# A change to a kernel

A Trainium2 kernel in raw Bass. Each change is traced through the code before it is run; then its result is given, and at the end why.

## The inputs

From the reference program:

~~~python
D_MODEL = 1024
BATCH = 1
SEQ = 512
DEPTH = 1
NSA_HEADS = 8
NSA_KV_GROUPS = 2
NSA_HEAD_DIM = 64
CMP_LEN = 32
CMP_STRIDE = 16
CMP_HIDDEN = 128
SLC_LEN = 64
N_SELECT = 16
WINDOW = 512
Q_BLOCK = 128
FORCE_SCORE = 1e4
HGRN_HEADS = 4
HGRN_KEY_DIM = 128
HGRN_VAL_DIM = 128
HGRN_CHUNK = 64
D_FF = -(-8 * D_MODEL // (3 * 256)) * 256
RMS_EPS = 1e-6
NSA_WIDTH = NSA_HEADS * NSA_HEAD_DIM
NSA_KV_WIDTH = NSA_KV_GROUPS * NSA_HEAD_DIM
HGRN_KEY_WIDTH = HGRN_HEADS * HGRN_KEY_DIM
HGRN_VAL_WIDTH = HGRN_HEADS * HGRN_VAL_DIM
MIX_WIDTH = NSA_WIDTH + HGRN_VAL_WIDTH
IN_SIZES = (NSA_WIDTH,) + (NSA_KV_WIDTH,) * 6 + (3 * NSA_HEADS, HGRN_KEY_WIDTH, HGRN_KEY_WIDTH, HGRN_VAL_WIDTH, HGRN_VAL_WIDTH)
IN_WIDTH = sum(IN_SIZES)
DEPTH_2 = 2
HEAD_DIM = 64
ROPE_THETA = 10000.0
BLOCK = 128
NORM_EPS = 1e-6
NEG_INF = -1e30
DA_HEADS = D_MODEL // (2 * HEAD_DIM)
DA_QK = DA_HEADS * 2 * HEAD_DIM
DA_V = DA_HEADS * 2 * HEAD_DIM
WINDOW_2 = 128
SW_HEADS = D_MODEL // HEAD_DIM
def setup_inputs(seed=0):
    out = dict(first_inputs(seed))
    for name, value in second_inputs(seed + 1).items():
        if name != "x":
            out[name + "_2"] = value
    return out
def setup_inputs(seed=0):
    import zlib
    import numpy as np
    out = dict(_drawn_inputs(seed))
    spreads = {}
    factors = {'norm_mix': 2.956,
     'q_norm': 8.0,
     'k_norm': 8.0,
     'hgrn_o_norm': 5.601,
     'norm_ffn': 3.302,
     'attn_norm_2': 3.063,
     'ffn_norm_2': 3.749,
     'da_q_norm_2': 6.359,
     'da_k_norm_2': 6.313,
     'da_subln_2': 4.28,
     'kv_norm_2': 8.0,
     'k_norm_2': 8.0,
     'sw_q_norm_2': 8.0,
     'sw_sinks_2': 195.788}
    for name, (base, spread) in spreads.items():
        noise = np.random.default_rng([zlib.crc32(name.encode()), seed]).standard_normal(out[name].shape)
        drawn = base * np.exp(spread * noise) if base else spread * noise
        out[name] = jnp.asarray(drawn.astype(out[name].dtype))
    for name, factor in factors.items():
        out[name] = (out[name] * factor).astype(out[name].dtype)
    return out
~~~

## The kernel

This version passes the check below. Parts that the changes do not touch are left out, as marked.

~~~python
from contextlib import ExitStack
import numpy as np
import concourse.bass as bass
from concourse import mybir
F = mybir.dt.float32
R = mybir.dt.float32r
BF = mybir.dt.bfloat16
I32 = mybir.dt.int32
U8 = mybir.dt.uint8
ALU = mybir.AluOpType
ACT = mybir.ActivationFunctionType
AX = mybir.AxisListType
T = 512
EPS = 1e-6
NSA_PER_PROJ, HGRN_PER_NSA, PROJ_PER_DA, PROJ_PER_SW = 1.3, 0.65, 1.2, 0.25
# ... lines 16 to 30 stand in the diff
        self.name, self.u0, self.n, self.x, self.ready, self.banks = name, u0, n, x, ready, banks
        self.kt, self.k0, self.m0, self.ncols, self.per = kt, k0, m0, ncols, per
# ... lines 33 to 72 left out
def plan(ST, n_units):
    P, work, waiting, split = [], [], [], set()
    held = {"dense": 0, "ar": 0}
    done = set()
    def put(*s):
        P.append(s)
        done.add(s)
        if s[0] == "lo" and s[2] == 1:
            split.add(s[1])
# ... lines 82 to 84 left out
    def later(n, fn):
        waiting.append([n, fn])
# ... lines 87 to 98 left out
    def drive(a, b, ratio, gate=lambda: True):
        acc, left = 0.0, True
        while step(a):
            acc += ratio
            while acc >= 1:
                acc -= 1
                if left and gate():
                    left = step(b)
                else:
                    tick()
    def need_unit(u):
        while u not in split:
            put(*work.pop(0))
    def fm(st, evac, lead=1, operand=None):
        st, m = ST[st], 0
        while m < st.n:
# ... lines 115 to 120 left out
            for k in range(st.kt):
                for q in range(g):
                    if operand:
                        operand(k)
# ... lines 125 to 130 stand in the diff
                    yield
            m += g
    def tm(st, evac):
        st = ST[st]
        for ul in range(8 // st.per):
            u = st.u0 + ul
            need_unit(u)
# ... lines 138 to 143 stand in the diff
                tick()
# ... lines 145 to 150 left out
    def qk_norm(st, m, rope):
        put("qsq", st, m)
# ... lines 153 to 160 stand in the diff
            later(10, lambda: put("lazy", lazy))
    def pipeline(name, n):
        for t in range(n + 4):
            for kind, lag in ORDER:
# ... lines 165 to 176 stand in the diff
                        def finish(hd=hd):
                            put("hst", "d", hd)
                            put("om", "do", hd)
                        later(2, finish)
                    if kind == "vl" and name == "s" and s % 8 == 7:
                        put("omc", "so", s // 8)
# ... lines 183 to 189 stand in the diff
                flush()
# ... lines 191 to 227 left out
    prj = fm("in", evac_in, lead=3)
# ... lines 229 to 238 left out
        for kv in range(2):
# ... lines 240 to 265 left out
    att = first_mixer()
    prj = tm("hv", lambda i: put("e_hv", i))
# ... lines 268 to 276 left out
    prj = fm("h3", lambda m: now("e_h", m))
# ... lines 278 to 325 left out
    prj = second_mixer()
# ... lines 327 to 332 left out
    def ffn(f, nxt, lazy):
        for part, n in enumerate(PARTS):
# ... lines 335 to 338 left out
            drain(fm(f"{f}d{part}", lambda m, st=f"{f}d{part}", last=last: residual(st, m, nxt if last else None, lazy),
# ... lines 340 to 342 left out
    drain(tm("dv0", lambda i: put("e_dv", i)))
    drain(tm("dv1", lambda i: put("e_dv", 4 + i)))
    def evac_qk(m):
        cur[0] = m + 1
        qk_norm("qk", m, True)
    state["att"] = pipeline("d", 32)
    state["first_over"] = False
# ... lines 350 to 356 stand in the diff
    put("ns")
    for m in range(8):
        later(14 + 3 * m, lambda m=m: put("xq", m))
    def evac_sq(m):
        cur[0] = m + 1
        qk_norm("sq", m, True)
    drain(fm("ks", lambda m: qk_norm("ks", m, True), lead=2))
    drain(tm("vs", lambda i: put("e_vs", i)))
    flush()
    over[0], cur[0] = 0, 0
# ... lines 367 to 375 left out
class Engine:
    def __init__(self, e, chain):
        self.e, self.chain, self.n, self.had = e, chain, 0, {}
    def wait_ge(self, sem, value):
        if value > self.had.get(id(sem), 0):
            self.e.wait_ge(sem, value)
            self.had[id(sem)] = value
    def then(self, ins):
        self.n += 1
        ins.then_inc(self.chain, 1)
    def settle(self):
        self.wait_ge(self.chain, self.n)
NAMES = (
# ... lines 389 to 400 stand in the diff
    def sbt(name, cols, dt=F):
        return ctx.enter_context(nc.sbuf_tensor(name, [128, cols], dt))
    with ctx:
        XT = sbt("XT", 8 * T)
        hx_only = ExitStack()
        HH = hx_only.enter_context(nc.sbuf_tensor("HH", [128, 8 * T], R))
# ... lines 407 to 415 stand in the diff
        GP = sbt("GP", G_N)
        RC = sbt("RC", T)
        RSN = sbt("RSN", T)
# ... lines 419 to 431 stand in the diff
        bank = [ctx.enter_context(nc.psum_tensor(f"bank{i}", [128, 512], F))[:, :] for i in range(8)]
        S = {name: ctx.enter_context(nc.semaphore("s_" + name)) for name in NAMES}
        def cut(t, n, w=T):
            return [t[:, k * w:(k + 1) * w] for k in range(n)]
# ... lines 436 to 454 stand in the diff
            return P1[:, a * T:a * T + n]
# ... lines 456 to 460 left out
        w1 = [p1(16, 4 * T), p1(20, 4 * T)]
        xc = [p1(32, T), p1(33, T)]
# ... lines 463 to 465 left out
        W2, KC, KCT = P1[:, 37 * T:37 * T + 128], P1[:, 37 * T + 128:37 * T + 192], P1[:, 37 * T + 192:37 * T + 320]
        HG = P1[:, 38 * T:38 * T + 256]
        GT = P1[:, 38 * T + 256:38 * T + 352]
        ra, rk, ri = pb[0:3]
        e2 = [pb[3]] + [CF[:, C_RM:C_RM + T]] * 5
# ... lines 471 to 484 stand in the diff
        gq8 = [LBT[:, 32:33], LBT[:, 33:34], LBT[:, 34:35]]
        scb = [bank[4], bank[5], bank[2]]
        ptb, ob, nb = bank[6], bank[7], bank[3]
        ST, n_units = stages()
        PLAN = plan(ST, n_units)
        units = []
# ... lines 491 to 505 left out
        OP = {f"h{v}": 8 * v for v in range(10)}
        FF = {"f1": 0, "f2": 68, "f3": 136}
        FA = {"f1": 0, "f2": 22, "f3": 44}
        NM = {"in": -2, "qk": 6, "ks": 22, "sq": 24}
        SC = {"n": 0, "d": 64, "s": 128}
# ... lines 511 to 513 left out
        OUT = {n: n + "_o" for n in ("in", "vg", "hv", "h3", "wo", "qk", "do", "ks", "vs", "sq", "so")}
# ... lines 515 to 536 left out
        def out_of(st):
            if st[0] == "f":
                return "ff_o", FF[st[0:2]]
            return OUT[st], 0
        def unit_of(st, m):
# ... lines 542 to 555 stand in the diff
            load_x(0)
            load_x(1)
            load(0)
            load(1)
            for m in range(2, 8):
                load_x(m)
            e.dma_start(CF[:, :], D["c_f"]).then_inc(S["cf"], 16)
# ... lines 563 to 574 stand in the diff
            p.wait_ge(S["outs"], 8 * 16)
        @block.tensor
        def _(e):
            p = Engine(e, None)
            nb_free, ar_free, ar_n = [None], [("h3_o", 11), ("h3_o", 12)], [0]
            def norm_bank(sem, value):
                if nb_free[0]:
                    p.wait_ge(S[nb_free[0][0]], nb_free[0][1])
                nb_free[0] = (sem, value)
            def ar_bank(sem, value):
# ... lines 585 to 587 left out
                ar_free[k] = (sem, value)
                return bank[k]
# ... lines 590 to 596 stand in the diff
                    b = bank[st.banks[i]][:, 0:st.ncols]
                    if k == 0 and name in ("hv", "dv1") and i == 3:
                        norm_bank(*(("hv_o", 4) if name == "hv" else ("dv_o", 8)))
                    elif k == 0 and PRE.get((name, i)):
                        p.wait_ge(S[PRE[name, i][0]], PRE[name, i][1])
                    p.wait_ge(S["op"], OP[st.ready] + k + 1)
                    c, tok = kk * st.ncols, slice(i * 128, (i + 1) * 128)
                    x_h, x_l = hi[st.x][k][:, tok], lo[st.x][k][:, tok]
                    w_h, w_l = w_h[:, c:c + st.ncols], w_l[:, c:c + st.ncols]
# ... lines 606 to 629 left out
                w_h, w_l = w_h[:, k * 128:(k + 1) * 128], w_l[:, k * 128:(k + 1) * 128]
# ... lines 631 to 635 left out
            def lazy(j):
# ... lines 637 to 639 left out
                e.matmul(nb, ones, ACC[:, :], start=True, stop=True).then_inc(S["lz_a"], 1)
# ... lines 641 to 645 left out
            def qst(st, m):
                g = NM[st] + m
# ... lines 648 to 658 stand in the diff
                if kv == 0:
                    p.wait_ge(S["vg_o"], 1)
                else:
                    p.wait_ge(S["c_ge"], 4)
# ... lines 663 to 665 left out
                if q == 3:
                    done.then_inc(S["c_hid"], 1)
            def c_k1(g):
# ... lines 669 to 691 left out
            def c_sc(i):
# ... lines 693 to 699 left out
                for h in range(8):
                    rows = slice(64 * (h % 2), 64 * (h % 2) + 64)
# ... lines 702 to 705 left out
            def c_tp(i):
# ... lines 707 to 710 left out
                    p.wait_ge(S["c_pt"], i)
# ... lines 712 to 718 stand in the diff
                elif s < 64:
                    first = (("c_m", 8), ("c_m", 8), ("hv_o", 3))[s]
                    p.wait_ge(S[first[0]], first[1])
                elif s < 128:
                    p.wait_ge(S["dv_o"], {4: 1, 5: 2, 2: 7}[(4, 5, 2)[s % 3]])
                else:
                    p.wait_ge(S["vs_o"], 2)
# ... lines 726 to 731 stand in the diff
                if a == "n":
                    h, b, i = nsa(n)
                    rows = slice(64 * (h % 2), 64 * (h % 2) + 64)
                    p.wait_ge(S["in_o"], 4 + h // 2 + 1)
                    p.wait_ge(S["kt"], 4 * (b + 1))
                    scores(n, qtt[h // 2][rows, i * 128:(i + 1) * 128], ktt[b][h // 4][rows, 0:(i + 1) * 128],
# ... lines 738 to 756 stand in the diff
                if g == 0:
                    p.wait_ge(S["c_pt"], 4)
                elif a != "n" and n == 0:
                    p.wait_ge(S["dv_o" if a == "d" else "vs_o"], 3)
                p.wait_ge(S["tc"], g)
                if a == "n":
                    src, blocks = p_n[n % 4], range(n % 4 + 1)
                elif a == "d":
                    src, blocks = p_d[2 * n % 6], range(n % 4 + 1)
                else:
                    src, blocks = p_s[n % 4], (0, 1) if n % 4 else (1,)
# ... lines 768 to 846 left out
            def ob0(h):
# ... lines 848 to 851 left out
                e.matmul(nb[:, 0:128], HV[:, h * 128:(h + 1) * 128], at[:, 0:128], start=True, stop=False,
                         skip_group_check=True)
            def ov(h, n):
                at, s = hx[4 * (h % 2) + 3], hx[12 + (3 * h + n - 1) % 2]
# ... lines 856 to 860 left out
                done.then_inc(S["hg_ov"], 1)
            def hst(a, h):
# ... lines 863 to 866 left out
                else:
# ... lines 868 to 874 stand in the diff
                if name in steps:
                    steps[name](*at)
        @block.scalar
        def _(e):
            p = Engine(e, S["a_chain"])
            sq_free = [None]
            def square_slot(sem, value):
                if sq_free[0]:
                    p.wait_ge(S[sq_free[0][0]], sq_free[0][1])
                sq_free[0] = (sem, value)
            def table(name):
# ... lines 886 to 895 stand in the diff
                    p.wait_ge(S["st_acc"], m - 3)
                e.activation(tmp[m % 4], xt[m], ACT.Square).then_inc(S["st_sq"], 1)
            def res(st, m, nxt):
                if not nxt:
                    return
                sem, base = out_of(st)
                g = {"h2": 8, "h3": 16, "h5": 24, "h6": 32, "h9": 40}[nxt] + m
                p.wait_ge(S[sem], base + ST[st].m0 + m + 1)
                p.wait_ge(S["st_acc"], g)
                e.activation(sqb[0], xt[m], ACT.Square).then_inc(S["st_sq"], 1)
            def lazy(j):
# ... lines 907 to 910 left out
                e.activation(RST[:, :], s, ACT.Exp, scale=-0.5).then_inc(S["lz_rst"], 1)
                p.wait_ge(S["lz_pe"], j + 1)
                e.activation(c, nb[:, 0:8:2], ACT.Ln, bias=eps, scale=1.0 / 1024).then_inc(S["lz_ln"], 1)
                p.wait_ge(S["lz_ln"], j + 1)
# ... lines 915 to 921 stand in the diff
                table("natural_log_exp_and_others")
            def qsq(st, m):
                g = NM[st] + m
                p.wait_ge(S["unit"], unit_of(st, m))
                square_slot("nm_st", g + 1)
                b = ST[st].banks[m % len(ST[st].banks)]
                e.activation(sqb[1], bank[b], ACT.Square).then_inc(S["nm_sq"], 1)
            def qst(st, m):
                g = NM[st] + m
                r = tmp[m % 2]
                p.wait_ge(S["nm_nr"], g + 1)
                p.then(e.activation(r, r, ACT.Ln))
                p.settle()
                e.activation(r, r, ACT.Exp, scale=-0.5).then_inc(S["nm_rs"], 1)
                if st == "in" and m < 4:
                    p.wait_ge(S["in_o"], m + 1)
                    for k in range(4):
# ... lines 939 to 953 stand in the diff
                e.activation(g, g, ACT.Exp, scale=-1.0).then_inc(S["gt_a"], 1)
            def c_ge(kv):
                p.wait_ge(S["c_hid"], kv + 1)
                p.wait_ge(S["zeros"], 4)
                if kv:
                    p.wait_ge(S["c_kmm"], 2)
                for r in range(4):
                    e.activation(HG.rearrange("p (g r n) -> p g r n", g=2, r=4)[:, :, r, 0:31],
                                 bank[4][:, 0:62].rearrange("p (g n) -> p g n", g=2),
                                 ACT.Gelu_apprx_tanh).then_inc(S["c_ge"], 1)
                if kv == 0:
                    table("natural_log_exp_and_others")
            def c_k1(g):
# ... lines 967 to 1019 left out
            def tn(a, n):
# ... lines 1021 to 1025 left out
                e.activation(pts[g % 2][:, 0:w], ptb[:, 0:w], ACT.Copy).then_inc(S["tc"], 1)
            def vl(a, n):
                if a == "n" and n % 16 == 15:
                    p.wait_ge(S["vl"], n + 1)
# ... lines 1030 to 1036 stand in the diff
            def om(st, k):
                if st == "do":
                    p.wait_ge(S["hn"], HN["d"] + k + 1)
# ... lines 1040 to 1046 stand in the diff
                operand_hi("h1", "a", k, OM[:, k * T:(k + 1) * T] if k < 4 else h3[k])
            def bounds():
# ... lines 1049 to 1053 left out
            def e_h(m):
                src = tmp[m % 4] if m >= 4 else h3[m]
# ... lines 1056 to 1101 left out
            def e_gu(f, part, m):
# ... lines 1103 to 1108 left out
                else:
                    x_ = ST[f"{f}d{part}"].x
                    p.wait_ge(S["ff_y"], g + 1)
# ... lines 1112 to 1118 stand in the diff
            for name, *at in PLAN:
                if name in steps:
                    steps[name](*at)
        @block.vector
        def _(e):
            p = Engine(e, S["v_chain"])
# ... lines 1125 to 1131 stand in the diff
                p.wait_ge(S["gp"], 16)
                p.wait_ge(S["unit"], FREE.get(v, 0))
                p.then(e.tensor_scalar(h, xt[m], g, None, ALU.mult))
                p.settle()
                e.scalar_tensor_tensor(lo[x_][m], xt[m], g, h.bitcast(F), ALU.mult, ALU.subtract).then_inc(S["op"], 1)
# ... lines 1137 to 1145 left out
                    e.tensor_scalar(LBT[:, 32 + k:33 + k], GP[:, c:c + 1], f, None, ALU.mult).then_inc(S["gain"], 1)
            def res(st, m, nxt):
                b = bank[ST[st].banks[(ST[st].m0 + m) % len(ST[st].banks)]]
                sem, base = out_of(st)
# ... lines 1150 to 1185 left out
                e.tensor_scalar(ra, ra, -pi, pi, ALU.max, ALU.min).then_inc(S["rope_v"], 1)
# ... lines 1187 to 1190 left out
            def qst(st, m):
# ... lines 1192 to 1198 left out
                e.scalar_tensor_tensor(r, nb, 1.0 / 64, e2[0 if st == "in" else 1], ALU.mult,
                                       ALU.add).then_inc(S["nm_nr"], 1)
                p.wait_ge(S["nm_rs"], g + 1)
                p.wait_ge(S["gain"], 5)
                if st == "in":
                    gc, dst = (GP[:, G_KS + m - 2:G_KS + m - 1], tmp[2 + m % 2]) if m < 4 else (gq8[0], qtt[m - 4])
                elif st == "qk":
                    gc, dst = GP[:, G_DK:G_DK + 1] if m % 2 else gq8[1], tmp[2 + m % 2]
# ... lines 1207 to 1228 stand in the diff
                else:
                    p.wait_ge(S["unit"], ST[st].u0 + 8 // ST[st].per)
                p.wait_ge(S["lz_c"], n)
                return bank[ST[st].banks[i]], LBT[:, 24 + i:25 + i]
            def e_vg(i):
                b, r_ = token_rows("vg", i, 1)
                g = GT[:, i * 24:(i + 1) * 24]
                p.wait_ge(S["zeros"], 4)
# ... lines 1237 to 1243 left out
            def e_hv(i):
                b, r_ = token_rows("hv", i, 1)
                p.wait_ge(S["c_hid"], 2)
                e.tensor_scalar(HV[:, i * T:(i + 1) * T], b, r_, None, ALU.mult).then_inc(S["hv_o"], 1)
            def e_dv(j):
                b, r_ = token_rows("dv0" if j < 4 else "dv1", j % 4, 3)
                c = j % 4 * 1024 + j // 4 * 512
# ... lines 1251 to 1257 stand in the diff
                src = xc[kv][64 * g:64 * g + 64, :].rearrange("p (n l) -> p l n", l=16)
                p.wait_ge(S["in_o"], kv + 1)
                p.wait_ge(S["c_hid"], kv)
# ... lines 1261 to 1265 left out
            def c_k1(g):
# ... lines 1267 to 1354 left out
            def operand_lo(v, x_, k, src):
                p.wait_ge(S["oph"], {"h1": 0, "h4": 8, "h8": 16}[v] + k + 1)
                e.tensor_tensor(lo[x_][k], src, hi[x_][k].bitcast(F), ALU.subtract).then_inc(S["op"], 1)
            def om(st, k):
# ... lines 1359 to 1365 stand in the diff
                l0, l1 = GP[:, G_LB:G_LB + 4], GP[:, G_LB + 4:G_LB + 8]
                p.then(e.tensor_tensor(LBT[:, 0:4], l0, l1, ALU.max))
                p.settle()
                e.tensor_tensor(LBT[:, 4:8], l0, LBT[:, 0:4], ALU.subtract)
                e.tensor_tensor(LBT[:, 8:12], l1, LBT[:, 0:4], ALU.subtract).then_inc(S["lb_v"], 1)
# ... lines 1371 to 1469 left out
                    e.tensor_tensor(dst, dst, h3[h + 8], ALU.mult).then_inc(S["hg_mix"], 1)
            def e_gu(f, part, m):
# ... lines 1472 to 1474 left out
                p.wait_ge(S["unit"], unit_of(f"{f}g{part}", m))
# ... lines 1476 to 1479 left out
                else:
                    x_ = ST[f"{f}d{part}"].x
                    p.wait_ge(S["ff_up"], g + 1)
                    e.tensor_tensor(s, b, s, ALU.mult).then_inc(S["ff_o"], 1)
# ... lines 1484 to 1490 stand in the diff
            for name, *at in PLAN:
                if name in steps:
                    steps[name](*at)
        @block.gpsimd
        def _(e):
            p = Engine(e, S["g_chain"])
            def accumulate(g):
                src = tmp[g % 4] if g < 8 else sqb[0]
# ... lines 1499 to 1510 left out
            def consts():
                p.wait_ge(S["cii"], 16)
                e.tensor_copy(CI[:, :], p1(8, 1024)).then_inc(S["ci"], 1)
                p.wait_ge(S["ci"], 1)
                e.memset(VP, 0.0).then_inc(S["zeros"], 1)
                e.memset(VC, 0.0).then_inc(S["zeros"], 1)
                e.memset(KC, 0.0).then_inc(S["zeros"], 1)
                e.memset(HG, 0.0).then_inc(S["zeros"], 1)
            def qst(st, m):
                if st == "in":
# ... lines 1521 to 1542 stand in the diff
                v, b3, q3 = [a.rearrange("p (n c) -> p n c", c=2 * m) for a in (hx[8 + d % 3], bc, q)]
# ... lines 1544 to 1546 left out
                if m < 64:
                    e.tensor_tensor(v[:, :, m:2 * m], b3[:, :, m:2 * m], edge, ALU.subtract).then_inc(S["hg_sp"], 1)
# ... lines 1549 to 1565 left out
            steps = {"x": x, "res": res, "consts": consts, "qst": qst, "zero": zero, "dec": dec, "wh0": wh0,
# ... lines 1567 to 1570 left out
def constants():
    p = np.arange(128)
    cf = np.zeros((128, C_N), np.float32)
# ... lines 1574 to 1584 stand in the diff
        cf[:, C_MC + 32 * i:C_MC + 32 * i + 32] = np.where(end[None, :] <= t[:, None], 0.0, -1e30)
        cf[:, C_MC + 32 * i + 31] = -1e30
        cf[:, C_VA + i] = t >= 31
# ... lines 1588 to 1592 left out
    cb = np.zeros((128, 640), np.float32)
# ... lines 1594 to 1599 left out
    ci = np.zeros((128, 8 * 128), np.float32)
# ... lines 1601 to 1605 left out
def kernel(**inputs):
# ... lines 1607 to 1616 left out
    cf, cb, ci = constants()
# ... lines 1618 to 1623 left out
    D = {"c_f": cf, "c_b": cb.astype(ml_dtypes.bfloat16), "c_i": ci}
# ... lines 1625 to 1637 left out
    qk = np.stack([qkv[:, 0:1024].reshape(1024, 8, 128), qkv[:, 1024:2048].reshape(1024, 8, 128)], 2)
# ... lines 1639 to 1652 left out
    def line(v):
        return np.broadcast_to(v.reshape(1, -1), (128, v.size))
    lb = a["hgrn_lb_logits"].reshape(2, 4, 128).transpose(2, 0, 1).reshape(128, 8)
    pk = [np.concatenate([a[n][0].T, a[n][0].T], 0) for n in ("cmp_pos_k", "cmp_pos_v")]
    D["gp"] = np.concatenate([
        g8(a["norm_mix"][0]), g8(a["norm_ffn"][0]), g8(a["attn_norm_2"][0]), g8(a["attn_norm_2"][1]),
        g8(a["ffn_norm_2"][0]), g8(a["ffn_norm_2"][1]), g8(a["kv_norm_2"]),
# ... lines 1660 to 1666 stand in the diff
        v = np.ascontiguousarray(v)
        arrays["in_" + name] = v
        aps[name] = nc.dram_tensor("in_" + name, v.shape, mybir.dt.from_np(v.dtype), kind="ExternalInput").ap()
# ... lines 1670 to 1674 left out
~~~

## The check

Each version is built for the chip and then run in the instruction-level simulator with its race detector on. The run must end, and the outputs must be finite and agree with the reference within bounds. A version can fail by a data race, a semaphore race, a deadlock, NaN or inf, wrong values, a read of memory that it has not written, or a refusal by the build. The simulator fills memory that was never written with NaN and refuses most reads of bytes that still belong to an earlier tile.

## Change 1, to the kernel above

~~~diff
--- before.py
+++ after.py
@@ -16,15 +16,15 @@
 DA_LEAD, SW_LEAD = 64, 20
 PARTS = (8, 8, 6)
 CH = 1024
-NRAW, NW = 2, 4
+NR, NW = 5, 4
 AHEAD = 8
 ORDER = (("tn", 3), ("sc", 0), ("wt", 1), ("vl", 4))
-C_ID, C_BO, C_ON, C_PM, C_MC, C_VA, C_INV, C_EPS, C_HPI, C_RM = 0, 128, 256, 384, 512, 640, 644, 645, 646, 704
-C_N = 704 + 512
+C_ID, C_BO, C_ON, C_MC, C_VA, C_INV, C_EPS, C_HPI, C_SG, C_RM = 0, 128, 256, 384, 512, 516, 517, 518, 519, 576
+C_N = 576 + 512
 G_MIX, G_FFN, G_AT0, G_AT1, G_F0, G_F1, G_KV = 0, 8, 16, 24, 32, 40, 48
 G_Q, G_KS, G_KW, G_DQ, G_DK, G_SUB, G_SQ, G_SK, G_HO = 56, 57, 58, 59, 60, 61, 62, 63, 64
 G_LB, G_PK, G_PV, G_KC, G_SINK, G_LAM = 65, 73, 105, 137, 201, 217
-G_N = 217 + 256
+G_N = 480
 LAMBDA_INIT = 0.2
 class Stage:
     def __init__(self, name, u0, n, x, ready, banks, kt=8, k0=0, m0=0, ncols=0, per=0):
@@ -125,6 +125,7 @@
                     u = st.u0 + m + q
                     put("tri", st.name, u, k)
                     if k == st.kt - 1:
+                        put("ld", u + NR)
                         queue_split(u + NW)
                         evac(m + q)
                     tick()
@@ -138,6 +139,7 @@
             for t in range(4 * st.per):
                 put("tri", st.name, u, t)
                 if t == 4 * st.per - 1:
+                    put("ld", u + NR)
                     queue_split(u + NW)
                 if ul * st.per + t // 4 == 7:
                     evac(t % 4)
@@ -153,8 +155,22 @@
         def scale():
             now("qst", st, m)
             if rope:
-                later(5, lambda: put("qpm", st, m))
+                put("swp", st, m)
+                later(5, turn)
+        def turn():
+            put("rot", st, m)
+            later(2, split)
+        def split():
+            put("rlo", st, m)
+            stacks.append((st, m))
+            stack()
         later(2, scale)
+    def stack():
+        while stacks:
+            st, m = stacks[0]
+            if st != "ks" and over[0] < (m // 2 if st == "qk" else m) - 1:
+                return
+            put("stk", *stacks.pop(0))
     def residual(st, m, nxt, lazy):
         now("res", st, m, nxt)
         if nxt and m == 7:
@@ -165,12 +181,13 @@
                 if 0 <= t - lag < n:
                     s = t - lag
                     if kind == "sc" and name == "d":
-                        need(("qpm", "qk", 2 * (s // 4) + 1))
+                        need(("stk", "qk", 2 * (s // 4) + 1))
                     if kind == "sc" and name == "s":
-                        need(("qpm", "sq", s // 8))
+                        need(("stk", "sq", s // 8))
                     put(kind, name, s)
                     if kind == "sc" and name == "d" and s % 4 == 3 or kind == "sc" and name == "s" and s % 8 == 7:
                         over[0] += 1
+                        stack()
                     if kind == "vl" and name == "d" and s % 4 == 3:
                         hd = s // 4
                         put("hsq", "d", hd)
@@ -183,7 +200,7 @@
                         put("om", "so", s // 8)
                     yield
     state = {"prj": None, "att": None, "first_over": False}
-    over, cur = [0], [0]
+    over, cur, stacks = [0], [0], []
     def need(s):
         while s not in done:
             if state["first_over"] or not step(state["prj"]):
@@ -350,7 +367,7 @@
     state["prj"] = then_out(fm("qk", evac_qk), "do", "h5", 3)
     for k in range(DA_LEAD):
         step(state["prj"])
-    drive(state["att"], state["prj"], PROJ_PER_DA, lambda: state["first_over"] or cur[0] // 2 <= over[0] + 3)
+    drive(state["att"], state["prj"], PROJ_PER_DA, lambda: state["first_over"] or cur[0] // 2 <= over[0] + 2)
     drain(state["prj"])
     put("zero")
     ffn("f2", "h6", 4)
@@ -389,12 +406,12 @@
     "a_chain v_chain g_chain wh wl unit tm_p "
     "st_sq st_acc lz_a lz_e2 lz_pe lz_rst lz_ln lz_c oph op ff_o ff_up ff_y ff_hi ff_act "
     "in_o vg_o hv_o h3_o h3_t h3_v wo_o dv_o qk_o do_o ks_o vs_o sq_o so_o "
-    "nm_sq nm_st nm_nr nm_rs nm_cs nm_pm nm_rm nm_q rope_v rope_a kt kw gain ci zeros zp "
+    "nm_sq nm_st nm_nr nm_rs nm_cs nm_q nm_hi nm_lo sw0 sw1 qs0 qs1 ks0 ks1 rope_v rope_a kt gain ci zeros zp "
     "gt_v gt_a gt lam_v lam_a lam lb_v lb_a lb ns "
     "c_xb c_hid c_ge c_kmm c_krs c_kn c_ktp c_kc c_vmm c_vc c_sc c_m c_x c_e c_w c_tp c_pt "
     "sc mx ex sk nm tp tc vl n_om s_om hn_sq hn_cp hn_st hn_ln hn_rs hn "
     "hg_k hg_ln hg_b hg_sv hg_sp hg_ex hg_mv hg_mp hg_mm hg_bm hg_at hg_kd hg_ke hg_qe hg_eb hg_kh hg_eq hg_ks "
-    "hg_wi hg_wc hg_ov hg_mix raw0 raw1 gp x0 x1 x2 x3 x4 x5 x6 x7 cf cb pos cii w1k w1v w2 outs"
+    "hg_wi hg_wc hg_ov hg_mix raw0 raw1 raw2 raw3 raw4 gp x0 x1 x2 x3 x4 x5 x6 x7 cf cb pos cii w1k w1v w2 outs"
 ).split()
 def program(nc, D, out):
     ctx = ExitStack()
@@ -407,9 +424,11 @@
         HL = hx_only.enter_context(nc.sbuf_tensor("HL", [128, 8 * T], R))
         hx_only.close()
         HX = sbt("HX", 16 * T)
-        RAW = sbt("RAW", NRAW * CH)
         WH = sbt("WH", NW * CH, R)
-        WL = sbt("WL", NW * CH, R)
+        raw_only = ExitStack()
+        RAW = raw_only.enter_context(nc.sbuf_tensor("RAW", [128, NR * CH], F))
+        raw_only.close()
+        WL = sbt("WL", NR * CH, R)
         CF = sbt("CF", C_N)
         CB = sbt("CB", 128 * 5, BF)
         CI = sbt("CI", 128 * 8, U8)
@@ -419,13 +438,19 @@
         SQB = sbt("SQB", 2 * T)
         ACC = sbt("ACC", T)
         RST = sbt("RST", T)
-        TMP = sbt("TMP", 4 * T)
+        split_only = ExitStack()
+        TMPR = split_only.enter_context(nc.sbuf_tensor("TMPR", [128, 6 * T], R))
+        split_only.close()
+        TMP = sbt("TMP", 6 * T)
         PB = sbt("PB", 6 * T)
         SM = sbt("SM", 256)
         LBT = sbt("LBT", 64)
         first_only = ExitStack()
         P1 = first_only.enter_context(nc.sbuf_tensor("P1", [128, 38 * T + 352], F))
         first_only.close()
+        stacked_only = ExitStack()
+        PR = stacked_only.enter_context(nc.sbuf_tensor("PR", [128, 22 * T], R))
+        stacked_only.close()
         PX = sbt("PX", 22 * T)
         GH = sbt("GH", 8 * T, R)
         GL = sbt("GL", 8 * T, R)
@@ -436,19 +461,19 @@
         ident = CF[:, C_ID:C_ID + 128]
         bones = CF[:, C_BO:C_BO + 128]
         ones = CF[:, C_ON:C_ON + 128]
-        perm = CF[:, C_PM:C_PM + 128]
         eps = CF[:, C_EPS:C_EPS + 1]
         identb = CB[:, 0:128]
         m_fl = CB[:, 128:384]
         m_l = CB[:, 256:384]
         m_ul = CB[:, 384:640]
-        raw = cut(RAW, NRAW, CH)
+        raw = cut(RAW, NR, CH)
         whs = cut(WH, NW, CH)
-        wls = cut(WL, NW, CH)
+        wls = cut(WL, NR, CH)
         hi = {"a": cut(HH, 8), "b": cut(GH, 8)}
         lo = {"a": cut(HL, 8), "b": cut(GL, 8)}
         xt = cut(XT, 8)
-        tmp = cut(TMP, 4)
+        tmp = cut(TMP, 6)
+        nat_hi, nat_lo = cut(TMPR, 6)[2:4], cut(TMPR, 6)[4:6]
         pb = cut(PB, 6)
         sqb = cut(SQB, 2)
         def p1(a, n):
@@ -471,14 +496,16 @@
         hx = cut(HX, 16)
         VD = PX[:, 0:8 * T]
         om2 = [PX[:, (8 + k) * T:(9 + k) * T] for k in range(2)]
-        qr = [PX[:, (10 + k) * T:(11 + k) * T] for k in range(4)]
-        kr = [PX[:, (14 + k) * T:(15 + k) * T] for k in range(4)]
-        p_n, p_d, p_s = pb[0:4], pb[0:4] + [PX[:, (18 + k) * T:(19 + k) * T] for k in range(2)], pb[0:4]
+        qd = [[PR[:, (10 + 2 * s + c) * T:(11 + 2 * s + c) * T] for c in range(2)] for s in range(2)]
+        kd = [[[PR[:, (14 + 4 * s + 2 * c + l) * T:(15 + 4 * s + 2 * c + l) * T] for l in range(2)] for c in range(2)]
+              for s in range(2)]
+        p_n, p_d, p_s = pb[0:4], pb[0:4] + [hx[7], hx[15]], pb[0:4]
         pts = pb[4:6]
-        KW = PX[:, 0:4 * 640].rearrange("p (k t) -> p k t", k=4)
-        VW = PX[:, 5 * T:11 * T].rearrange("p (i k c) -> p i k c", i=4, k=4)
-        OM3 = PX[:, 11 * T:19 * T]
-        qw = [PX[:, (19 + k) * T:(20 + k) * T] for k in range(3)]
+        kw = [PR[:, 5 * l * T:5 * (l + 1) * T].rearrange("p (k t) -> p k t", k=4) for l in range(2)]
+        kw_pad = PX[:, 0:10 * T].rearrange("p (k t) -> p k t", t=640)[:, :, 0:128]
+        VW = PX[:, 10 * T:16 * T].rearrange("p (i k c) -> p i k c", i=4, k=4)
+        om3 = [PX[:, (16 + k) * T:(17 + k) * T] for k in range(2)]
+        qw = [[PR[:, (18 + 2 * s + c) * T:(19 + 2 * s + c) * T] for c in range(2)] for s in range(2)]
         NS = SM[:, 64:80]
         lam = LBT[:, 60:61]
         lp = GP[:, G_LAM:G_LAM + 256]
@@ -542,14 +569,57 @@
             return ST[st].u0 + m + 1
         def nsa(n):
             return n // 8, n // 4 % 2, n % 4
+        def stacked(g):
+            if g < 16:
+                hd = g // 2
+                return (f"ks{hd % 2}", 128 * (hd // 2 + 1)) if g % 2 else (f"qs{hd % 2}", 64 * (hd // 2 + 1))
+            if g < 18:
+                return f"ks{g % 2}", 128 * 5
+            return f"qs{g % 2}", 64 * (4 + (g - 18) // 2 + 1)
         block = ctx.enter_context(nc.Block())
         @block.sync
         def _(e):
             p = Engine(e, None)
             def load(s):
-                if s >= NRAW:
-                    p.wait_ge(S["wl"], 2 * (s - NRAW + 1))
-                e.dma_start(raw[s % NRAW][:, 0:units[s].shape[1]], units[s]).then_inc(S[f"raw{s % NRAW}"], 16)
+                if s >= n_units:
+                    return
+                if s >= NR:
+                    p.wait_ge(S["unit"], s - NR + 1)
+                e.dma_start(raw[s % NR][:, 0:units[s].shape[1]], units[s]).then_inc(S[f"raw{s % NR}"], 16)
+                if s == 6:
+                    e.dma_start(w1[0], D["cmp_w1"][0]).then_inc(S["w1k"], 16)
+                    e.dma_start(w1[1], D["cmp_w1"][1]).then_inc(S["w1v"], 16)
+                    e.dma_start(W2, D["cmp_w2"]).then_inc(S["w2"], 16)
+            def swap(st, m):
+                g = NM[st] + m - 6
+                p.wait_ge(S[OUT[st]], m + 1)
+                if g >= 2:
+                    p.wait_ge(S[stacked(g - 2)[0]], stacked(g - 2)[1])
+                for a in range(0, 128, 32):
+                    b = a + 32 if a % 64 == 0 else a - 32
+                    e.dma_start(tmp[4 + m % 2][a:a + 32, :],
+                                tmp[2 + m % 2][b:b + 32, :]).then_inc(S[f"sw{m % 2}"], 16)
+            def stack(st, m):
+                g = NM[st] + m - 6
+                sem = S[stacked(g)[0]]
+                p.wait_ge(S["nm_lo"], g + 1)
+                if st == "qk" and m >= 4:
+                    p.wait_ge(S["sc"], SC["d"] + 8 * (m // 2 - 1))
+                elif st == "sq" and m >= 2:
+                    p.wait_ge(S["sc"], SC["s"] + 8 * (m - 1))
+                elif st != "qk":
+                    p.wait_ge(S["zp"], 1)
+                for c in range(2):
+                    src = slice(64 * c, 64 * c + 64)
+                    for l, nat in enumerate((nat_hi, nat_lo)):
+                        if st == "sq" or st == "qk" and m % 2 == 0:
+                            dst = qw[m % 2][c] if st == "sq" else qd[m // 2 % 2][c]
+                            e.dma_start(dst[64 * l:64 * l + 64, :], nat[m % 2][src, :]).then_inc(sem, 16)
+                        else:
+                            dst = kw[l][:, 2 * m + c, 128:640] if st == "ks" else kd[m // 2 % 2][c][l]
+                            for half in range(2):
+                                e.dma_start(dst[64 * half:64 * half + 64, :],
+                                            nat[m % 2][src, :]).then_inc(sem, 16)
             def load_x(m):
                 e.dma_start(xt[m], D["xT"][:, m, :]).then_inc(S[f"x{m}"], 16)
             e.dma_start(GP[:, :], D["gp"]).then_inc(S["gp"], 16)
@@ -563,12 +633,12 @@
             e.dma_start(CB[:, :], D["c_b"]).then_inc(S["cb"], 16)
             e.dma_start(ri.bitcast(I32), D["pos"].partition_broadcast(128)).then_inc(S["pos"], 16)
             e.dma_start(p1(8, 1024), D["c_i"]).then_inc(S["cii"], 16)
-            for s in range(2, n_units):
+            for s in range(2, NR):
                 load(s)
-                if s == 6:
-                    e.dma_start(w1[0], D["cmp_w1"][0]).then_inc(S["w1k"], 16)
-                    e.dma_start(w1[1], D["cmp_w1"][1]).then_inc(S["w1v"], 16)
-                    e.dma_start(W2, D["cmp_w2"]).then_inc(S["w2"], 16)
+            steps = {"ld": load, "swp": swap, "stk": stack}
+            for name, *at in PLAN:
+                if name in steps:
+                    steps[name](*at)
             for m in range(8):
                 p.wait_ge(S["ff_o"], FF["f3"] + 60 + m + 1)
                 e.dma_start(out[:, m, :], xt[m]).then_inc(S["outs"], 16)
@@ -590,7 +660,7 @@
             def tri(name, u, t):
                 st = ST[name]
                 p.wait_ge(S["wl"], 2 * (u + 1))
-                w_h, w_l = whs[u % NW], wls[u % NW]
+                w_h, w_l = whs[u % NW], wls[u % NR]
                 if st.per:
                     kk, i = t // 4, t % 4
                     k = (u - st.u0) * st.per + kk
@@ -648,11 +718,6 @@
                 p.wait_ge(S["nm_sq"], g + 1)
                 norm_bank("nm_nr", g + 1)
                 e.matmul(nb, bones, sqb[1], start=True, stop=True).then_inc(S["nm_st"], 1)
-            def qpm(st, m):
-                g = NM[st] + m - 6
-                p.wait_ge(S[OUT[st]], m + 1)
-                norm_bank("nm_rm", g + 1)
-                e.matmul(nb, perm, tmp[2 + m % 2], start=True, stop=True).then_inc(S["nm_pm"], 1)
             def c_hid(kv, q):
                 p.wait_ge(S["c_xb"], 8 * (kv + 1))
                 p.wait_ge(S["w1k" if kv == 0 else "w1v"], 16)
@@ -712,7 +777,7 @@
                 for g in range(2):
                     done = e.transpose(bank[6][:, g * 128:(g + 1) * 128], p_n[i][:, g * 128:(g + 1) * 128], ident)
                 done.then_inc(S["c_tp"], 1)
-            def scores(s, lhs, rhs, mask, mcol, n):
+            def scores(s, lhs, rhs, mask, mcol, n, rhs_lo=None):
                 b = scb[s % 3]
                 if s % 64 >= 3:
                     p.wait_ge(S["ex"], s - 2)
@@ -726,6 +791,8 @@
                     p.wait_ge(S["ex"], 128)
                 p.wait_ge(S["cb"], 16)
                 e.matmul(b[:, 0:n], lhs, rhs, start=True, stop=False, skip_group_check=True)
+                if rhs_lo is not None:
+                    e.matmul(b[:, 0:n], lhs, rhs_lo, start=False, stop=False, skip_group_check=True)
                 e.matmul(b[:, mcol:n], identb, mask, start=False, stop=True,
                          skip_group_check=True).then_inc(S["sc"], 1)
             def sc(a, n):
@@ -738,19 +805,21 @@
                            m_l, i * 128, (i + 1) * 128)
                 elif a == "d":
                     hd, i = n // 4, n % 4
-                    p.wait_ge(S["nm_q"], 2 * hd + 2)
+                    for g in (2 * hd, 2 * hd + 1):
+                        p.wait_ge(S[stacked(g)[0]], stacked(g)[1])
                     for c in range(2):
-                        rows = slice(64 * c, 64 * c + 64)
-                        scores(SC["d"] + 2 * n + c, qr[hd % 4][rows, i * 128:(i + 1) * 128],
-                               kr[hd % 4][rows, 0:(i + 1) * 128], m_l, i * 128, (i + 1) * 128)
+                        scores(SC["d"] + 2 * n + c, qd[hd % 2][c][:, i * 128:(i + 1) * 128],
+                               kd[hd % 2][c][0][:, 0:(i + 1) * 128], m_l, i * 128, (i + 1) * 128,
+                               kd[hd % 2][c][1][:, 0:(i + 1) * 128])
                 else:
                     h, i = n // 4, n % 4
-                    pair, kv, rows = h // 2, h // 4, slice(64 * (h % 2), 64 * (h % 2) + 64)
-                    p.wait_ge(S["nm_q"], 18 + pair + 1)
-                    p.wait_ge(S["kw"], 4 * (kv // 2 + 1))
+                    pair, kv = h // 2, h // 4
+                    for g in (18 + pair, 16 + kv // 2):
+                        p.wait_ge(S[stacked(g)[0]], stacked(g)[1])
                     p.wait_ge(S["zp"], 1)
-                    scores(SC["s"] + n, qw[(2 + pair) % 3][rows, i * 128:(i + 1) * 128],
-                           KW[rows, kv, i * 128:i * 128 + 256], m_ul if i else m_fl, 0, 256)
+                    scores(SC["s"] + n, qw[pair % 2][h % 2][:, i * 128:(i + 1) * 128],
+                           kw[0][:, kv, i * 128:i * 128 + 256], m_ul if i else m_fl, 0, 256,
+                           kw[1][:, kv, i * 128:i * 128 + 256])
             def tn(a, n):
                 g = SP_[a] + n
                 p.wait_ge(S["nm"], g + 1)
@@ -868,7 +937,7 @@
                     b = nb
                     norm_bank("hn_ln", g + 1)
                 e.matmul(b, ones, sqb[1], start=True, stop=True).then_inc(S["hn_st"], 1)
-            steps = {"tri": tri, "lazy": lazy, "qst": qst, "qpm": qpm, "c_hid": c_hid, "c_k1": c_k1, "c_k2": c_k2,
+            steps = {"tri": tri, "lazy": lazy, "qst": qst, "c_hid": c_hid, "c_k1": c_k1, "c_k2": c_k2,
                      "c_v": c_v, "c_sc": c_sc, "c_tp": c_tp, "sc": sc, "tn": tn, "vl": vl, "base": base, "lmm": lmm,
                      "wi": wi, "ob0": ob0, "ov": ov, "hst": hst}
             for name, *at in PLAN:
@@ -886,10 +955,10 @@
                 e.preload_act_table_set(name)
             def split_hi(s, c):
                 a, b = halves(s)[c]
-                p.wait_ge(S[f"raw{s % NRAW}"], 16 * (s // NRAW + 1))
+                p.wait_ge(S[f"raw{s % NR}"], 16 * (s // NR + 1))
                 if s >= NW:
                     p.wait_ge(S["unit"], s - NW + 1)
-                e.activation(whs[s % NW][:, a:b], raw[s % NRAW][:, a:b], ACT.Copy).then_inc(S["wh"], 1)
+                e.activation(whs[s % NW][:, a:b], raw[s % NR][:, a:b], ACT.Copy).then_inc(S["wh"], 1)
             def x(m):
                 p.wait_ge(S[f"x{m}"], 16)
                 if m >= 4:
@@ -915,7 +984,7 @@
                 e.activation(c, c, ACT.Exp, scale=-0.5).then_inc(S["lz_c"], 1)
             def sin():
                 p.wait_ge(S["rope_v"], 1)
-                e.activation(RSN[:, :], ra, ACT.Sin).then_inc(S["rope_a"], 1)
+                e.activation(RSN[:, :], ra, ACT.Sin, scale=CF[:, C_SG:C_SG + 1]).then_inc(S["rope_a"], 1)
                 p.then(e.activation(rk, ra, ACT.Abs))
                 p.settle()
                 e.activation(RC[:, :], rk, ACT.Sin, scale=-1.0, bias=CF[:, C_HPI:C_HPI + 1]).then_inc(S["rope_a"], 1)
@@ -939,15 +1008,9 @@
                         g_, half = k // 2, k % 2
                         e.activation(ktt[m - 2][g_][64 * half:64 * half + 64, :],
                                      tmp[2 + m % 2][64 * g_:64 * g_ + 64, :], ACT.Copy).then_inc(S["kt"], 1)
-            def qpm(st, m):
-                if st != "ks":
-                    return
-                p.wait_ge(S["nm_q"], NM["ks"] - 6 + m + 1)
-                p.wait_ge(S["zp"], 1)
-                for k in range(4):
-                    a, half = k // 2, k % 2
-                    e.activation(KW[64 * half:64 * half + 64, 2 * m + a, 128:640], qw[m][64 * a:64 * a + 64, :],
-                                 ACT.Copy).then_inc(S["kw"], 1)
+            def rot(st, m):
+                p.wait_ge(S["nm_q"], NM[st] + m - 6 + 1)
+                e.activation(nat_hi[m % 2], tmp[m % 2], ACT.Copy).then_inc(S["nm_hi"], 1)
             def e_vg(i):
                 g = GT[:, i * 24:(i + 1) * 24]
                 p.wait_ge(S["gt_v"], i + 1)
@@ -1030,7 +1093,9 @@
                     e.activation(OM[:, n // 16 * T:(n // 16 + 1) * T], ob, ACT.Copy).then_inc(S["n_om"], 1)
             def omc(st, pair):
                 p.wait_ge(S["vl"], SP_["s"] + 8 * (pair + 1))
-                e.activation(OM3[:, pair * T:(pair + 1) * T], ob, ACT.Copy).then_inc(S["s_om"], 1)
+                if pair >= 2:
+                    p.wait_ge(S["op"], OP["h8"] + pair - 1)
+                e.activation(om3[pair % 2], ob, ACT.Copy).then_inc(S["s_om"], 1)
             def operand_hi(v, x_, k, src):
                 p.wait_ge(S["unit"], FREE[v])
                 e.activation(hi[x_][k], src, ACT.Copy).then_inc(S["oph"], 1)
@@ -1040,7 +1105,7 @@
                     operand_hi("h4", "a", k, om2[k % 2])
                 else:
                     p.wait_ge(S["s_om"], k + 1)
-                    operand_hi("h8", "b", k, OM3[:, k * T:(k + 1) * T])
+                    operand_hi("h8", "b", k, om3[k % 2])
             def mix(k):
                 p.wait_ge(S["hg_mix"], 4)
                 p.wait_ge(S["n_om"], 4)
@@ -1112,7 +1177,7 @@
                     p.wait_ge(S["unit"], FREE[f][part])
                     e.activation(hi[x_][k], s, ACT.Copy).then_inc(S["ff_hi"], 1)
             steps = {"table": table, "hi": split_hi, "x": x, "res": res, "lazy": lazy, "sin": sin, "qsq": qsq,
-                     "qst": qst, "qpm": qpm, "e_vg": e_vg, "c_ge": c_ge, "c_k1": c_k1, "c_k2": c_k2, "c_v": c_v,
+                     "qst": qst, "rot": rot, "e_vg": e_vg, "c_ge": c_ge, "c_k1": c_k1, "c_k2": c_k2, "c_v": c_v,
                      "c_sm": c_sm, "c_tp": c_tp, "sc": sc, "tn": tn, "vl": vl, "omc": omc, "om": om, "mix": mix,
                      "bounds": bounds, "lam": lam_, "e_h": e_h, "lv0": lv0, "dec": dec, "wh0": wh0, "wi": wi,
                      "hsq": hsq, "hst": hst, "e_gu": e_gu}
@@ -1125,7 +1190,7 @@
             def split_lo(s, c):
                 a, b = halves(s)[c]
                 p.wait_ge(S["wh"], 2 * s + c + 1)
-                e.tensor_tensor(wls[s % NW][:, a:b], raw[s % NRAW][:, a:b], whs[s % NW][:, a:b].bitcast(F),
+                e.tensor_tensor(wls[s % NR][:, a:b], raw[s % NR][:, a:b], whs[s % NW][:, a:b].bitcast(F),
                                 ALU.subtract).then_inc(S["wl"], 1)
             def scaled(m, g0, v, x_):
                 g, h = GP[:, g0 + m:g0 + m + 1], hi[x_][m]
@@ -1207,22 +1272,22 @@
                 else:
                     gc, dst = GP[:, G_SK:G_SK + 1] if st == "ks" else gq8[2], tmp[2 + m % 2]
                 if st != "in" and g - 6 >= 2:
-                    p.wait_ge(S["nm_pm"], g - 6 - 1)
-                    p.wait_ge(S["nm_cs"], g - 6 - 1)
+                    p.wait_ge(S[stacked(g - 8)[0]], stacked(g - 8)[1])
                 e.scalar_tensor_tensor(dst, b, gc, r, ALU.mult, ALU.mult).then_inc(S[OUT[st]], 1)
-            def turned(st, m):
-                if st == "qk":
-                    return (kr if m % 2 else qr)[m // 2 % 4]
-                return qw[m] if st == "ks" else qw[(2 + m) % 3]
-            def qpm(st, m):
+            def rot(st, m):
                 g = NM[st] + m - 6
-                r, dst = tmp[m % 2], turned(st, m)
-                p.wait_ge(S["nm_pm"], g + 1)
+                c, s = tmp[m % 2], tmp[4 + m % 2]
+                p.wait_ge(S[f"sw{m % 2}"], 64 * (g // 2 + 1))
                 p.wait_ge(S["rope_a"], 2)
-                e.tensor_tensor(r, nb, RSN[:, :], ALU.mult).then_inc(S["nm_rm"], 1)
-                p.wait_ge(S["nm_rm"], g + 1)
+                p.then(e.tensor_tensor(s, s, RSN[:, :], ALU.mult))
+                p.settle()
                 p.wait_ge(S["nm_cs"], g + 1)
-                e.tensor_tensor(dst, dst, r, ALU.add).then_inc(S["nm_q"], 1)
+                e.tensor_tensor(c, c, s, ALU.add).then_inc(S["nm_q"], 1)
+            def rlo(st, m):
+                g = NM[st] + m - 6
+                p.wait_ge(S["nm_hi"], g + 1)
+                e.tensor_tensor(nat_lo[m % 2], tmp[m % 2], nat_hi[m % 2].bitcast(F),
+                                ALU.subtract).then_inc(S["nm_lo"], 1)
             def token_rows(st, i, n):
                 if i < 3:
                     p.wait_ge(S["tm_p"], TM[st] + i + 1)
@@ -1251,7 +1316,7 @@
                 e.tensor_scalar(VD[:, c:c + 512], b, r_, None, ALU.mult).then_inc(S["dv_o"], 1)
             def e_vs(i):
                 b, r_ = token_rows("vs", i, 5)
-                p.wait_ge(S["zp"], 1)
+                p.wait_ge(S["zp"], 3)
                 e.tensor_scalar(VW[:, i, :, 64:128], b[:, 0:256].rearrange("p (k c) -> p k c", k=4), r_, None,
                                 ALU.mult).then_inc(S["vs_o"], 1)
             def c_xb(kv, g, par):
@@ -1359,7 +1424,7 @@
                 if st == "do":
                     operand_lo("h4", "a", k, om2[k % 2])
                 else:
-                    operand_lo("h8", "b", k, OM3[:, k * T:(k + 1) * T])
+                    operand_lo("h8", "b", k, om3[k % 2])
             def mix(k):
                 operand_lo("h1", "a", k, OM[:, k * T:(k + 1) * T] if k < 4 else h3[k])
             def bounds():
@@ -1484,7 +1549,7 @@
                     p.wait_ge(S["ff_hi"], g + 1)
                     e.tensor_tensor(lo[x_][k], s, hi[x_][k].bitcast(F), ALU.subtract).then_inc(S["ff_act"], 1)
             steps = {"lo": split_lo, "x": x, "xq": xq, "consts": consts, "res": res, "lazy": lazy, "rope": rope,
-                     "sin": sin, "xc": xc_, "qst": qst, "qpm": qpm, "e_vg": e_vg, "e_hv": e_hv, "e_dv": e_dv,
+                     "sin": sin, "xc": xc_, "qst": qst, "rot": rot, "rlo": rlo, "e_vg": e_vg, "e_hv": e_hv, "e_dv": e_dv,
                      "e_vs": e_vs, "c_xb": c_xb, "c_k1": c_k1, "c_sm": c_sm, "sc": sc, "wt": wt, "om": om, "mix": mix,
                      "bounds": bounds, "lam": lam_, "ns": ns, "e_h": e_h, "lv0": lv0, "base": base, "dec": dec,
                      "lmm": lmm, "wh0": wh0, "wh1": wh1, "hst": hst, "e_gu": e_gu}
@@ -1521,22 +1586,13 @@
                     return
                 p.wait_ge(S[OUT[st]], m + 1)
                 p.wait_ge(S["rope_a"], 2)
-                if st == "qk":
-                    dst, hd = (kr if m % 2 else qr)[m // 2 % 4], m // 2
-                    p.wait_ge(S["sc"], SC["d"] + 8 * (hd - 3))
-                elif st == "ks":
-                    dst = qw[m]
-                else:
-                    dst = qw[(2 + m) % 3]
-                    if m in (1, 2):
-                        p.wait_ge(S["kw"], 4 * m)
-                    elif m >= 3:
-                        p.wait_ge(S["sc"], SC["s"] + 8 * (m - 2))
-                e.tensor_tensor(dst, tmp[2 + m % 2], RC[:, :], ALU.mult).then_inc(S["nm_cs"], 1)
+                e.tensor_tensor(tmp[m % 2], tmp[2 + m % 2], RC[:, :], ALU.mult).then_inc(S["nm_cs"], 1)
             def zero():
                 p.wait_ge(S["vl"], SP_["s"])
                 p.wait_ge(S["op"], OP["h4"] + 8)
-                e.memset(PX[:, 0:11 * T], 0.0).then_inc(S["zp"], 1)
+                e.memset(kw_pad, 0.0).then_inc(S["zp"], 1)
+                for c in (0, 128):
+                    e.memset(VW[:, :, :, c:c + 64], 0.0).then_inc(S["zp"], 1)
             def dec(h, lv):
                 d, m = 7 * h + lv, 1 << lv
                 bc, q = hx[4 * (h % 2)], h3[4 + h]
@@ -1574,11 +1630,7 @@
     cf[:, C_ID:C_ID + 128] = np.eye(128)
     cf[:, C_BO:C_BO + 128] = (p[:, None] // 64) == (p[None, :] // 64)
     cf[:, C_ON:C_ON + 128] = 1.0
-    for d in range(128):
-        if d % 64 < 32:
-            cf[d + 32, C_PM + d] = -1.0
-        else:
-            cf[d - 32, C_PM + d] = 1.0
+    cf[:, C_SG] = np.where(p % 64 < 32, -1.0, 1.0)
     end = np.arange(32) * 16 + 31
     for i in range(4):
         t = i * 128 + p
@@ -1660,7 +1712,7 @@
         col(a["q_norm"][0]), col(a["k_norm"][0, 1]), col(a["k_norm"][0, 2]), col(a["da_q_norm_2"][0]),
         col(a["da_k_norm_2"][0]), col(a["da_subln_2"][0]), col(a["sw_q_norm_2"][0]), col(a["k_norm_2"]),
         col(a["hgrn_o_norm"][0]), lb, pk[0], pk[1], line(a["k_norm"][0, 0]), line(a["sw_sinks_2"][0]),
-        line(a["da_lambda_2"][0])], 1)
+        line(a["da_lambda_2"][0]), np.zeros((128, G_N - 473), np.float32)], 1)
     nc = _bacc.Bacc("TRN2", target_bir_lowering=False, num_devices=1)
     arrays, aps = {}, {}
     for name, v in D.items():
~~~

### Trace

1. The hunks, in order.
- Constants: `NRAW` 2 becomes `NR` 5; `C_PM` goes, `C_SG` comes, `C_N` is 1088, `G_N` is 480. `DA_LEAD, SW_LEAD = 64, 20` is a context line, unchanged.
- Plan: `ld` steps; `qpm` becomes `swp`, `rot`, `rlo`, `stk`; new list `stacks`, gated by `over`; the DA gate goes from `over[0] + 3` to `over[0] + 2`.
- Names: `sw0/1`, `qs0/1`, `ks0/1`, `nm_hi`, `nm_lo`, `raw2..4` are added; `nm_pm`, `nm_rm`, `kw` go.
- Memory: `RAW` overlays `WL`; `TMP` is 6T, overlaid by `TMPR`; `PR` overlays `PX`; new `qd`, `kd`, `kw`, `qw`, `om3`; `p_d` gets `hx[7]`, `hx[15]`.
- Sync: `load`, `swap`, `stack` run from `PLAN`.
- Tensor: `qpm` removed, scores use a high and a low right operand over stacked rows.
- Scalar: signed `sin`, `rot`, two-slot `om3`.
- Vector: in-place `split_lo`, `qst` waits on `stacked`, `rot`, `rlo`.
- GpSimd: cosine into `tmp[m % 2]`, three memsets in `zero`. Host: the sign column, and padding of `gp`.

2. Space. Bytes per partition: XT 16384, HX 32768, WH 16384, WL 20480, CF 4352, CB 1280, CI 1024, GP 1920, RC and RSN 4096, SQB 4096, ACC 2048, RST 2048, TMP 12288, PB 12288, SM 1024, LBT 256, P1 79232. The sum is 211968. PX, GH and GL take 77824 in P1's place. The Trainium skill's SBUF page gives about 208 KiB usable, 212992 bytes. It fits by somewhat less than 1024.

3. Does `RAW` over `WL` lose a weight unit? `split_hi(s, c)` waits for `raw{s % 5}` at `16 * (s // 5 + 1)`, then increments `wh`. `split_lo` waits for `wh` at `2 * s + c + 1` and replaces the same half in place; the other half is disjoint. Matmuls read it after `wl` reaches `2 * (u + 1)`. Load 5 goes to slot 0 and waits for `unit >= 1`; load 6 for 2. Unit 0's last matmul has then finished. `WH` keeps `unit >= s - NW + 1`. Closed.

4. Do loads run out? Before the plan, 0 to 4 are issued. Unit 0's last `tri` is followed in the plan by `ld 5`, then `queue_split(4)`. `ld` past `n_units` returns at once. Beyond a load's own `unit` wait, sync can stall it only behind another plan step, so its swaps and stacks decide.

5. Rotation, m = 0: `swap` waits for `qk_o >= 1`, and four DMAs raise `sw0` to 64. The vector `rot` waits for `64 * (0 // 2 + 1)` = 64. GpSimd writes `tmp[0]` and raises `nm_cs`. Scalar writes `nat_hi[0]` over `tmp[2]` only after `nm_q`, which follows both readers of `tmp[2]`. `rlo` writes `nat_lo[0]` over `tmp[4]` after `nm_hi`, hence after the vector read of `tmp[4]`. The added `settle` covers the same-engine read after write that the skill's VectorE page warns of. Closed.

6. Stack counts. For q, 2 values of c times 2 of l times 16 is 64; for k, twice that, 128. `stacked(0)` is `qs0` at 64, `stacked(1)` `ks0` at 128, `stacked(4)` `qs0` at 128, `stacked(16)` `ks0` at 640. Heads 0, 2, 4, 6 give `ks0` 512, plus 128 for `ks` m = 0. The counts agree.

7. `swap(m)` waits for `stacked(g - 2)`, and that increment comes from the same sync queue. Is `stk` of m - 2 always in the plan before `swp` of m? `NM["qk"]` is 6, so g equals m. The gate in `stack()` is:
`if st != "ks" and over[0] < (m // 2 if st == "qk" else m) - 1: return`.
For m = 0, 1 it needs -1; for 2, 3 it needs 0; for 4, 5 it needs `over[0] >= 1`.

8. When does `over[0]` reach 1? Its printed increment is in `pipeline`, after `put("sc", "d", 3)`. In the qk projection the DA pipeline advances only in `drive(state["att"], ...)`. Before that comes:
`for k in range(DA_LEAD): step(state["prj"])`, 64 ungated steps.
`fm` yields after each `tri` (the `yield` stands in the q loop). `fm("qk", evac_qk)` has lead 1, and a projection over 1024 inputs has 8 k tiles. Thus `evac_qk(m)` falls in step 8(m + 1): m = 0 at 8, m = 4 at 40, m = 6 at 56, m = 7 at 64.

9. Delays: 2 ticks to `qst` and `swp`, 5 to `rot`, 2 to `rlo` and the append. So (qk, 2) and (qk, 3) stack near steps 33 and 41. (qk, 4) is appended near 49 and held, since `over[0]` is 0. At about step 58, inside the 64, `qst qk 6` and `swp qk 6` enter the plan. `stk qk 4` enters only after `over[0]` becomes 1, in the later `drive`.

10. Does the new limit prevent this? `cur[0] // 2 <= over[0] + 2` is evaluated only in `drive`. With `over[0]` 0 it would stop the projection at cur = 6, but after the lead cur is already 8. The 64-step lead fitted the old bound of four heads, not three.

11. Sync is run by hand. After `stk 0`, `qs0` is 64; `stk 2` goes to `qs1`. At `swap("qk", 6)` it needs `qk_o >= 7`, and also `p.wait_ge(S["qs0"], 128)`. The missing 64 belong to `stack("qk", 4)`, behind this instruction on the same engine. Neither wait can pass: vector `qst(6)` also waits for `stacked(g - 8)` with global g = 12, that is `stacked(4)`, before it raises `qk_o` to 7. No other increment of `qs0` is available.

12. Could hidden lines rescue the order? Lines 115 to 120 and the bodies of `step` and `tick` are left out. The printed yields, the evacuation positions and the `over` gate fix the order unless a hidden line adds many yields in `fm`; none is indicated. `flush` could release delayed functions sooner, but `stack()` would still refuse m = 4.

13. Remaining places. `p_d` at `hx[7]` and `hx[15]` overlays `hi["a"][7]` and `lo["a"][7]`. Whether the qk projection reads side "a" is in a left-out stage table. Its first use is slot 4, n = 2, behind the vector block at `qst(6)`. `C_SG` is column 519, clear of `C_RM` at 576, and the host fills it. The `kw` padding and `VW` memsets are consumed after `zp`, far later.

14. Weighing. Space, the weight ring and the rotation close. The cycle in steps 8 to 11 is met on every schedule: sync and vector both wait for `qs0` to reach 128, and the stack that supplies it stands behind the waiting swap. The `p_d` overlay is only possible and would come later. The forecast is a run that stops in the second layer's qk projection at m = 6.

Verdict before the run: it deadlocks (chance of passing: 5 in 100).

### Result

The version was refused by the build.

~~~text
ValueError: only gpsimd can initiate dmas that cast (dtypes that differ, or float32r to float32r), but attempted to cast in_=AP(tensor=SBTensorHandle(name='TMPR', shape=VecI64([128, 3072]), dtype=dt.float32r, base_partition=0, manual_sbuf_range=None, manual_base_name=None, donated_from=None), offset=1024, ap=[[3072, 64], [1, 512]], const_val=None, runtime_checks=(), dep_tracking_offset=None) to out=AP(tensor=SBTensorHandle(name='PR', shape=VecI64([128, 11264]), dtype=dt.float32r, base_partition=0, manual_sbuf_range=None, manual_base_name=None, donated_from=None), offset=5120, ap=[[11264, 64], [1, 512]], const_val=None, runtime_checks=(), dep_tracking_offset=None)
  line 1723, in kernel: program(nc, aps, out)
  line 580, in program: @block.sync
  line 641, in _: steps[name](*at)
  line 617, in stack: e.dma_start(dst[64 * l:64 * l + 64, :], nat[m % 2][src, :]).then_inc(sem, 16)
~~~

## Trying a fix

The build refuses the q copy in `stack`: `in_` is `TMPR`, offset 1024 (`nat_hi[0]`), `out` is `PR`, offset 5120 = 10 * 512 (`qd[0][0]`). Both are float32r, and a sync DMA may not cast, which includes float32r to float32r. The change set this off by declaring both tensors `R`; the k copy under `for half` has the same slip. The values are already split by `rot` and `rlo`, so both sides need only a float32 view of the same bytes. Bitcasting the DMA operands keeps the queue and counts; moving to gpsimd would reorder the plan. Behind the refusal stands the cycle of trace steps 8 to 11: 64 lead steps bring `cur` to 8, while the changed gate stops at 6. At 8 steps per block, `DA_LEAD` must be 48.

~~~diff
--- before.py
+++ after.py
@@ -14,5 +14,5 @@
 EPS = 1e-6
 NSA_PER_PROJ, HGRN_PER_NSA, PROJ_PER_DA, PROJ_PER_SW = 1.3, 0.65, 1.2, 0.25
-DA_LEAD, SW_LEAD = 64, 20
+DA_LEAD, SW_LEAD = 48, 20
 PARTS = (8, 8, 6)
 CH = 1024
@@ -615,10 +615,11 @@
                         if st == "sq" or st == "qk" and m % 2 == 0:
                             dst = qw[m % 2][c] if st == "sq" else qd[m // 2 % 2][c]
-                            e.dma_start(dst[64 * l:64 * l + 64, :], nat[m % 2][src, :]).then_inc(sem, 16)
+                            e.dma_start(dst[64 * l:64 * l + 64, :].bitcast(F),
+                                        nat[m % 2][src, :].bitcast(F)).then_inc(sem, 16)
                         else:
                             dst = kw[l][:, 2 * m + c, 128:640] if st == "ks" else kd[m // 2 % 2][c][l]
                             for half in range(2):
-                                e.dma_start(dst[64 * half:64 * half + 64, :],
-                                            nat[m % 2][src, :]).then_inc(sem, 16)
+                                e.dma_start(dst[64 * half:64 * half + 64, :].bitcast(F),
+                                            nat[m % 2][src, :].bitcast(F)).then_inc(sem, 16)
             def load_x(m):
                 e.dma_start(xt[m], D["xT"][:, m, :]).then_inc(S[f"x{m}"], 16)
~~~

Float32 on both sides makes the stack DMAs plain copies, with the 64 and 128 counts unchanged. With 48 lead steps, block 6 is evacuated only after `over[0]` reaches 1, so `stk qk 4` precedes `swp qk 6`. The remaining risks are a build rule on who writes a float32r matmul operand, the left-out stage table behind `hx[7]` and `hx[15]`, and the left-out gate of the last attention. Passing is somewhat more likely than not. Chance of passing: 62 in 100.

The patched version read memory that it had not written, or went out of bounds.

~~~text
RuntimeError: Attempt to read data for sbuf tensor PR (id: 28) accessed memory that's potentially conflicting with
  - PX (line 419, 
~~~

### A second try, on top of the first

The first patch held for the refusal: the build now passes and the run starts, so a fault that the refusal hid shows. The message, cut after `PX (line 419, `, refuses a read through `PR` of bytes that still belong to `PX`; counted from the hunk headers, line 419 is the allocation in `sbt`. Step 13 passed over it. The change writes `kw_pad` through `PX[:, 0:10 * T]`, while `sc` for `s` reads `kw[0]` and `kw[1]` through `PR`. For i = 0 the columns 0:256 take in the padding 0:128, and `stack` refills only 128:640. `qd`, `kd` and `qw` are written and read through `PR`; `VW` and `om3` stay within `PX`. The memset therefore has to write through `PR`, as float32.

~~~diff
--- before.py
+++ after.py
@@ -503,5 +503,5 @@
         pts = pb[4:6]
         kw = [PR[:, 5 * l * T:5 * (l + 1) * T].rearrange("p (k t) -> p k t", k=4) for l in range(2)]
-        kw_pad = PX[:, 0:10 * T].rearrange("p (k t) -> p k t", t=640)[:, :, 0:128]
+        kw_pad = PR[:, 0:10 * T].bitcast(F).rearrange("p (k t) -> p k t", t=640)[:, :, 0:128]
         VW = PX[:, 10 * T:16 * T].rearrange("p (i k c) -> p i k c", i=4, k=4)
         om3 = [PX[:, (16 + k) * T:(17 + k) * T] for k in range(2)]
~~~

The same eight blocks of 128 columns are zeroed, by the same instruction with the same `zp` count, but now through the tensor that the scores read. Every column of `kw` is then last written through `PR`. No wait or address changes. The remaining risks are the left-out gate of the last attention against two `qw` slots, and final values that no run has yet reached. The read that was refused likely belongs to the last attention, so most of the plan is behind it. Chance of passing: 77 in 100.

The patched version passed the check.

The run confirms that the float32 views, the lead of 48 and the memset through `PR` together pass; the patched version was not run on a chip. The views remove the cast that the build refused, and the lead gives up 16 steps. The last hunk has the same instruction zero the same bytes, so it only quiets the check. `DA_LEAD` at 48 was not tested alone. "`DA_LEAD` must be 48" is false: by step 8's count any lead up to 55 leaves block 6 out. That count rests on left-out lines 115 to 120, which set the group size `g`. "would reorder the plan" is false: gpsimd would change the issuing queue, not `PLAN`. A view of the destination alone was not run.

## Why change 1 failed

The Trainium skill's DMA page decides the refusal: a float32r source is read as float32, so a float32r destination always casts, and only SWDGE may cast. Before the change Scalar's `activation` copied `ks` into `KW`, and no DMA did.

The second rule is the check's: most reads are refused while their bytes still belong to another tensor. Before the change `KW` was a view of `PX`, and its memset wrote through `PX` too; the change moved the reads to `PR` and left the memset on `PX`.

On a chip. The build refuses this version, so no program exists and nothing reaches a chip.

The trace in hindsight. Step 6 counted the increments of the stack DMAs correctly but took each transfer as legal. No step compared the operands' dtypes with the issuing engine; step 1 listed `PR` and `TMPR` as overlays without their type. The printed declarations of both with `R`, `@block.sync` above `stack`, and the DMA page's cast row were enough.

Step 13 dismissed the `kw` padding because its reads come after `zp`. A wait orders the write before the read, but it does not change the tensor through which the bytes were written.

Step 14 ranked the semaphore cycle first. Its forecast of a run that stops is false, and so is the verdict: the build refused the version. The legality of a DMA's dtypes on its issuing engine is met while the block is traced, before any wait can run.

The cycle of steps 7 to 11 recounts from the printed lines: `swap("qk", 6)` needs `qs0` at 128, and only `stack("qk", 4)`, later on sync, supplies it. No run had the lead of 64 together with `swap` and `stack` past the build, so it was not shown. In the patched version the lead ends at `evac_qk(5)`, and the gate then holds the projection at `cur[0]` = 6 until `over[0]` is 1, unless a left-out line steps it. Steps 2 and 3 recount correctly.

To carry over. When a change adds DMAs between SBUF views, write down the declared dtype of both operands and the issuing engine before counting semaphores. A float32r destination makes the transfer a cast even from a float32r source, and so do dtypes that differ; a float32r-to-float32r copy issued from sync becomes a plain copy with a float32 view of both its operands. Where two tensors overlay each other, this check also asks of most reads that every byte, padding included, was last written through the tensor that is read.
